# A change to a kernel

A Trainium2 kernel in raw Bass. Each change is traced through the code before it is run; then its result is given, and at the end why.

## The inputs

From the reference program:

~~~python
D_MODEL = 1024
BATCH = 1
SEQ = 1024
DEPTH = 1
CHUNK = 64
HEAD_DIM = 64
NORM_EPS = 1e-6
SB_HEADS = 4
SB_BLOCK = 128
SWA_HEADS = 4
SWA_KV_HEADS = 2
SWA_GROUP = SWA_HEADS // SWA_KV_HEADS
SWA_WINDOW = 128
SWA_WINDOW_CHUNKS = SWA_WINDOW // CHUNK
GLA_HEADS = 4
GLA_DK = 64
GLA_DV = 128
GLA_GATE_RANK = 16
GLA_GATE_TAU = 16.0
SB_W = SB_HEADS * HEAD_DIM
SWA_QW = SWA_HEADS * HEAD_DIM
SWA_KVW = SWA_KV_HEADS * HEAD_DIM
GLA_KW = GLA_HEADS * GLA_DK
GLA_VW = GLA_HEADS * GLA_DV
MIX_W = SB_W + SWA_QW + GLA_VW
IN_SPLITS = (SB_W, SB_W, SB_W, SWA_QW, SWA_KVW, SWA_KVW, GLA_KW, GLA_KW, GLA_VW, GLA_VW, GLA_GATE_RANK)
IN_W = sum(IN_SPLITS)
PEER_HEADS = 8
PEER_KEYS = 128
PEER_EXPERTS = PEER_KEYS * PEER_KEYS
PEER_DQ = 256
PEER_TOPK = 16
PEER_TOKEN_BLOCK = 128
kernel_name = "hybrid_sb_swa_gla_peer_trunk"
F32 = jnp.float32
_drawn_inputs = setup_inputs
def setup_inputs(seed: int = 0) -> dict:
    key = jax.random.key(seed)
    ks = jax.random.split(key, 20)
    n = jax.random.normal
    L, D = DEPTH, D_MODEL
    return {
        "x": n(ks[0], (BATCH, SEQ, D), F32),
        "c": n(ks[1], (BATCH, D), F32),
        "w_ada": n(ks[2], (L, D, 6 * D), F32) * (0.3 * D ** -0.5),
        "b_ada": n(ks[3], (L, 6 * D), F32) * 0.01,
        "g_norm_mix": 1.0 + 0.02 * n(ks[4], (L, D), F32),
        "w_in": n(ks[5], (L, D, IN_W), F32) * D ** -0.5,
        "g_q": 1.0 + 0.02 * n(ks[6], (L, HEAD_DIM), F32),
        "g_k": 1.0 + 0.02 * n(ks[7], (L, HEAD_DIM), F32),
        "sinks": 0.5 * n(ks[8], (L, SWA_HEADS), F32),
        "w_gla_a": n(ks[9], (L, GLA_GATE_RANK, GLA_KW), F32) * GLA_GATE_RANK ** -0.5,
        "b_gla_a": 0.01 * n(ks[10], (L, GLA_KW), F32),
        "g_mix_out": 1.0 + 0.02 * n(ks[11], (L, MIX_W), F32),
        "w_out": n(ks[12], (L, MIX_W, D), F32) * MIX_W ** -0.5,
        "g_norm_ffn": 1.0 + 0.02 * n(ks[13], (L, D), F32),
        "w_peer_q": n(ks[14], (L, D, PEER_HEADS * PEER_DQ), F32) * D ** -0.5,
        "peer_keys": n(ks[15], (L, 2, PEER_KEYS, PEER_DQ // 2), F32) * (PEER_DQ // 2) ** -0.5,
        "peer_u": n(ks[16], (L, PEER_EXPERTS, D), F32) * D ** -0.5,
        "peer_v": n(ks[17], (L, PEER_EXPERTS, D), F32),
    }
def setup_inputs(seed=0):
    import zlib
    import numpy as np
    out = dict(_drawn_inputs(seed))
    spreads = {}
    factors = {'b_ada': 3.414,
     'g_norm_mix': 6.988,
     'g_q': 8.0,
     'g_k': 8.0,
     'sinks': 8.0,
     'w_gla_a': 3.623,
     'b_gla_a': 64.0,
     'g_mix_out': 21.594,
     'g_norm_ffn': 26.198}
    for name, (base, spread) in spreads.items():
        noise = np.random.default_rng([zlib.crc32(name.encode()), seed]).standard_normal(out[name].shape)
        drawn = base * np.exp(spread * noise) if base else spread * noise
        out[name] = __import__('jax').numpy.asarray(drawn.astype(out[name].dtype))
    for name, factor in factors.items():
        out[name] = (out[name] * factor).astype(out[name].dtype)
    return out
~~~

## The kernel

This version passes the check below. Parts that the changes do not touch are left out, as marked.

~~~python
from contextlib import ExitStack
import numpy as np
import concourse.bass as bass
from concourse import mybir
F32 = mybir.dt.float32
F32R = mybir.dt.float32r
U32 = mybir.dt.uint32
ALU = mybir.AluOpType
ACT = mybir.ActivationFunctionType
AX = mybir.AxisListType
LINE = 512
P = 128
T = 1024
NT = T // P
D = 1024
KD = D // P
HALF = 512
EPS = 1e-6
HD = 64
H = 4
# ... lines 21 to 23 left out
RANK = 16
# ... lines 25 to 30 left out
NFM = 8
TMW = 256
NTM = 7
TM_SBV, TM_SWQ, TM_SWK, TM_SWV, TM_GV, TM_GG = 0, 256, 512, 640, 768, 1280
QKG = 6
SWA_ORDER = (0, 2, 1, 3)
NA = 4
NB_TILES = NT - NA
TA = NA * P
TBD = NB_TILES * P
PICKS = P * NA
class Steps:
    def __init__(self, eng, sem):
        self.eng, self.sem, self.n = eng, sem, 0
    def link(self, ins):
        self.n += 1
        ins.then_inc(self.sem, 1)
        self.eng.wait_ge(self.sem, self.n)
TAKEN = []
def recycle(nc):
    nc.clear_and_free_semaphores(list(TAKEN))
# ... lines 52 to 58 left out
def allocators(nc, ctx):
    def sb(name, shape, dt=F32):
        return ctx.enter_context(nc.sbuf_tensor(name, shape, dt, align_bytes=LINE if dt is F32R else 32))
    def ps(name, shape, dt=F32):
        return ctx.enter_context(nc.psum_tensor(name, shape, dt))
    def sem(name):
        TAKEN.append(nc.alloc_semaphore(name))
        return TAKEN[-1]
    return sb, ps, sem
class Norm:
    def __init__(self, nc, ctx, k, src, which, hi, lo, tag):
        sb, ps, sem = allocators(nc, ctx)
        self.nc, self.k, self.src, self.which, self.hi, self.lo = nc, k, src, which, hi, lo
# ... lines 72 to 81 left out
        (self.ssq_ready, self.std_ready, self.rstd_ready, self.normed, self.turned_ready, self.full_ready,
         self.hi_ready, self.lo_ready, self.eps_ready) = map(
            sem, [tag + n for n in ("ssq_ready", "std_ready", "rstd_ready", "normed", "turned_ready", "full_ready",
                                    "hi_ready", "lo_ready", "eps_ready")])
# ... lines 86 to 101 left out
    def split_high(self, act, n):
        act.wait_ge(self.full_ready, n + 1)
        self.nc.scalar.activation(self.columns(self.hi, n), self.full[:, n % 2], ACT.Copy).then_inc(self.hi_ready, 1)
# ... lines 105 to 115 left out
    def modulate(self, dve, n):
        dve.wait_ge(self.turned_ready, n + 1)
        if n >= 2:
            dve.wait_ge(self.lo_ready, n - 1)
# ... lines 120 to 124 left out
    def split_low(self, pool, n):
        pool.wait_ge(self.hi_ready, n + 1)
        self.nc.gpsimd.tensor_tensor(self.columns(self.lo, n), self.full[:, n % 2],
                                     self.columns(self.hi, n).bitcast(F32), ALU.subtract).then_inc(self.lo_ready, 1)
# ... lines 129 to 153 left out
def adaln_and_norm(nc, k, d, constants, hi, lo):
    with ExitStack() as ctx:
        sb, ps, sem = allocators(nc, ctx)
        norm = Norm(nc, ctx, k, d["x"], 0, (hi,), (lo,), "n1_")
# ... lines 158 to 164 left out
        w = sb("w_ada_half", [P, BUF, KD, HALF])
        masked = sb("ada_masked", [P, HJ, P])
        column = sb("ada_column", [P, HJ])
        row = ps("mod_row", [P, BUF, HALF])
        w_in = [sem(f"ada_w_in{b}") for b in range(BUF)]
        const_in, c_in, small_in, c_sig_ready, c_ready, row_ready, row_taken, vec = map(sem, (
# ... lines 171 to 173 left out
        with nc.Block() as block:
            @block.sync
            def _(sp):
                def load_half(i):
                    m, h = halves[i]
                    src = d["w_ada"][:, m * D + h * HALF:m * D + (h + 1) * HALF].rearrange("(k p) n -> p k n", p=P)
# ... lines 180 to 182 left out
                for dst, name in constants:
                    sp.dma_start(dst[:], d[name]).then_inc(const_in, 16)
                for dst, name in ((b_col, "b_ada_col"), (g_col, "g_norm_col")):
                    sp.dma_start(dst[:], d[name]).then_inc(small_in, 16)
                for which, dst in enumerate((k.gate1, k.gate2)):
                    sp.dma_start(dst[:], d["b_gate_rep"][:, which]).then_inc(small_in, 16)
# ... lines 189 to 203 left out
            def _(pe):
                def multiply(i):
                    pe.wait_ge(w_in[i], 16)
                    for kk in range(KD):
                        mm = nc.tensor.matmul(row[:, i], c_rep[:, kk], w[:, i, kk],
                                              start=kk == 0, stop=kk == KD - 1)
# ... lines 210 to 219 left out
            def _(dve):
# ... lines 221 to 228 left out
                def take(i):
                    m, h = halves[i]
                    js = slice(h * HJ, (h + 1) * HJ)
                    dve.wait_ge(row_ready, i + 1)
                    nc.vector.tensor_tensor(masked[:], row[:, i].rearrange("p (j c) -> p j c", j=HJ),
                                            k.ident[:].unsqueeze(1).to_broadcast([P, HJ, P]),
                                            ALU.mult).then_inc(row_taken, 1)
                    dve.wait_ge(row_taken, i + 1)
# ... lines 237 to 252 left out
def project_in(nc, k, d, hi, lo, fm, tm, wide_row):
    with ExitStack() as ctx:
        sb, ps, sem = allocators(nc, ctx)
        raw = sb("w_in_raw", [P, 2, KD * TMW])
        whi = sb("w_in_hi", [P, 2, KD * TMW], F32R)
        wlo = sb("w_in_lo", [P, KD * TMW], F32R)
        out = ps("w_in_out", [P, 2, 2048])
        HJ = KD // 2
        BUFS = 4
        late = [(m, h) for m in (2, 5, 4, 3) for h in range(2)]
        LAST = len(late) * KD
        ada = [raw[:, b // 2, KD * P + b % 2 * HALF:KD * P + (b % 2 + 1) * HALF] for b in range(BUFS)]
        part = [wide_row[:, b * HALF:(b + 1) * HALF] for b in range(2)]
        decay = wide_row[:, 0:2 * NC].rearrange("p (g n) -> p g n", g=2)
        def spare(at):
            return tm[:, :, at:at + P]
        pre, soft, cum = ([spare(at), spare(at + P)] for at in (TM_GV, TM_GV + 2 * P, TM_GG))
        fresh, lr = spare(TM_GG + 2 * P)[:, 0], spare(TM_GG + 3 * P)[0:RANK]
        wa, ba = tm[0:RANK, 0, TM_SBV:TM_SBV + 2 * P], tm[:, 1, TM_SBV:TM_SBV + 2]
        ADD_AT, LOG_AT, SCAN_AT, EXP_AT, SCALE_AT = 3, 5, 9, 10, 11
        assert SCALE_AT <= NFM + 1 + TM_GV // TMW
        def tiles(a):
            return a.rearrange("p (t c) -> p t c", c=P)
        column = k.late_column
        ada_in = [sem(f"late_w_in{b}") for b in range(BUFS)]
# ... lines 278 to 307 stand in the diff
                def load_late(i):
                    m, h = late[i]
                    for kk in range(KD):
                        n = KD * i + kk
                        if n >= BUFS:
                            sp.wait_ge(ada_used, n - BUFS + 1)
                        src = d["w_ada"][kk * P:(kk + 1) * P, m * D + h * HALF:m * D + (h + 1) * HALF]
                        sp.dma_start(ada[n % BUFS], src).then_inc(ada_in[n % BUFS], 16)
# ... lines 316 to 324 stand in the diff
                            sp.dma_start(dst, src).then_inc(gate_in, 16)
                    if 1 <= n <= len(late):
                        load_late(n - 1)
            @block.scalar
            def _(act):
                def logs(g):
                    act.wait_ge(capped, g + 1)
                    s.link(nc.scalar.activation(soft[g], soft[g], ACT.Exp))
                    nc.scalar.activation(soft[g], soft[g], ACT.Ln, bias=1.0).then_inc(soft_ready, 1)
                def exponentials(g):
# ... lines 335 to 337 left out
                    ends = cum[g].rearrange("p t (n c) -> p t n c", c=CHUNK)[:, :, :, CHUNK - 1]
                    nc.scalar.activation(decay[:, g].rearrange("p (t n) -> p t n", t=NT), ends, ACT.Exp,
                                         scale=1.0 / TAU).then_inc(e_ready, 1)
                s = Steps(act, act_vec)
                load_exp_and_ln(nc)
                for n, (kind, j, wide) in enumerate(jobs):
                    act.wait_ge(w_arrived[n % 2], 16 * (n // 2 + 1))
                    if n >= 2:
                        act.wait_ge(done, n - 1)
# ... lines 347 to 353 stand in the diff
                        if n == EXP_AT:
# ... lines 355 to 361 stand in the diff
                def accumulate(i):
                    if i >= 2:
                        dve.wait_ge(row_ready, i - 1)
                    for kk in range(KD):
                        n = KD * i + kk
                        dve.wait_ge(ada_in[n % BUFS], 16 * (n // BUFS + 1))
                        c = k.c_act[:, kk:kk + 1]
                        if kk == 0:
                            last = nc.vector.tensor_scalar(part[i % 2], ada[n % BUFS], c, None, ALU.mult)
# ... lines 371 to 375 left out
                def take(i):
                    m, h = late[i]
                    which, js, at = m // 3, slice(h * HJ, (h + 1) * HJ), slice(h * HALF, (h + 1) * HALF)
                    row = out[:, (i + 1) % 2, 3 * HALF:4 * HALF]
                    dve.wait_ge(row_ready, i + 1)
                    if m in (2, 5):
                        gate = (k.gate1, k.gate2)[which][:, at]
                        nc.vector.tensor_tensor(gate, gate, row, ALU.subtract).then_inc(row_taken, 1)
                    elif m == 3:
                        nc.vector.tensor_tensor(k.shift[:, which, js], k.b_col[:, m, js], row[:, 0:HJ],
                                                ALU.subtract).then_inc(row_taken, 1)
                    else:
                        s.link(nc.vector.tensor_tensor(column[:], k.b_col[:, m, js], row[:, 0:HJ], ALU.subtract))
                        nc.vector.scalar_tensor_tensor(k.scale[:, which, js], column[:], 1.0, k.g_col[:, which, js],
                                                       ALU.add, ALU.mult).then_inc(row_taken, 1)
                def add_bias(g):
                    if g == 0:
                        dve.wait_ge(gate_in, 48)
                    for h in range(2):
                        dve.wait_ge(pre_ready, 2 * g + h + 1)
                        last = nc.vector.tensor_scalar(pre[g][:, h * NA:(h + 1) * NA],
                                                       tiles(out[:, h, 2 * HALF:3 * HALF]),
# ... lines 398 to 407 left out
                def scale_q_and_k(g):
                    dve.wait_ge(e_ready, 3 * g + 3)
                    q, key = tiles(fm[:, 4 + g]), tiles(fm[:, 6 + g])
                    nc.vector.scalar_tensor_tensor(q, q, float(HD) ** -0.5, soft[g], ALU.mult, ALU.mult).then_inc(q_scaled, 1)
                    nc.vector.tensor_tensor(key, key, pre[g], ALU.mult).then_inc(k_scaled, 1)
                for n, (kind, j, wide) in enumerate(jobs):
                    dve.wait_ge(hi_ready, n + 1)
                    if n >= 1:
                        dve.wait_ge(done, n)
# ... lines 417 to 423 stand in the diff
                        accumulate(n)
                    if n in (ADD_AT, ADD_AT + 1):
                        add_bias(n - ADD_AT)
                    for g in range(2):
                        if n == SCAN_AT:
                            accumulate_logs(g)
                        if n == SCALE_AT:
                            scale_q_and_k(g)
# ... lines 432 to 438 stand in the diff
                    m, h = late[i]
                    row = out[:, (i + 1) % 2, 3 * HALF:4 * HALF]
                    pe.wait_ge(ada_used, KD * (i + 1))
                    if i >= 2:
                        pe.wait_ge(row_taken, i - 1)
                    if m in (2, 5):
                        mm = nc.tensor.matmul(row, k.neg_ones[:], part[i % 2], start=True, stop=True)
                    else:
                        for j in range(HJ):
# ... lines 448 to 450 left out
                def gate_rows(g):
                    if g == 0:
                        pe.wait_ge(gate_in, 48)
                        pe.wait_ge(evacuated, 1)
                    for h in range(2):
                        if g:
                            pe.wait_ge(pre_taken, h + 1)
                        nc.tensor.matmul(out[:, h, 2 * HALF:3 * HALF], wa[:, g * P:(g + 1) * P], lr[:, h * NA:(h + 1) * NA],
                                         start=True, stop=True).then_inc(pre_ready, 1)
                for n, (kind, j, wide) in enumerate(jobs):
# ... lines 461 to 474 stand in the diff
                            for i, (a, b) in enumerate(low_weights_last):
# ... lines 476 to 482 stand in the diff
                            at = slice(s * HALF, (s + 1) * HALF)
                            for i, (a, b) in enumerate([(wh, hi), (wh, lo)] * KD + [(wl, hi)] * KD):
                                if s == 0 and i == 2 * KD:
                                    pe.wait_ge(lo_ready, n + 1)
                                kk = i // 2 if i < 2 * KD else i - 2 * KD
                                mm = nc.tensor.matmul(out[0:wide, n % 2, at], a[:, kk], b[:, kk, at],
                                                      start=i == 0, stop=i == 3 * KD - 1)
                            if s == 0 and 1 <= n <= len(late):
                                late_rows(n - 1)
                    mm.then_inc(done, 1)
def stick_breaking(nc, k, d, fm, tm, o, w_out, clear):
    units = [(h, j) for h in range(H) for j in range(NT - 1, -1, -1)]
    REST = slice(H * HD, D)
    SQRT_AT = NT + 1
    SCALE_AT = SQRT_AT + 3
    assert SCALE_AT + 2 * NT <= len(units)
    DEPTH = 3
    def banks(j0):
        a = j0 * P
        return [(x, y) for x, y in ((a, HALF), (max(a, HALF), T)) if x < y]
    with ExitStack() as ctx:
        sb, ps, sem = allocators(nc, ctx)
# ... lines 505 to 515 left out
        out = ps("sb_out", [P, 2, HALF])
# ... lines 517 to 521 left out
        with nc.Block(no_gpsimd_drain=True) as block:
            @block.sync
            def _(sp):
                w_out.load(sp, 0, w_out.first[0])
                clear.part(sp, 1)
                clear.done(sp)
            @block.tensor
            def _(pe):
                def scores(u):
                    h, j = units[u]
                    rows = slice((h % 2) * HD, (h % 2 + 1) * HD)
                    if u >= DEPTH:
                        pe.wait_ge(w_ready, u - DEPTH + 1)
                    for a, b in banks(j):
                        mm = nc.tensor.matmul(z[:, u % DEPTH, a:b], fm[rows, 2 + h // 2, j * P:(j + 1) * P],
                                              fm[rows, h // 2, a:b], start=True, stop=False, skip_group_check=True)
# ... lines 538 to 551 left out
                def values(u):
# ... lines 553 to 556 left out
                    for n in range(NT - 1, j - 1, -1):
                        mm = nc.tensor.matmul(out[:, h % 2, n * HD:(n + 1) * HD], w[:, u % 2, n * P:(n + 1) * P],
                                              tm[:, j, TM_SBV + h * HD:TM_SBV + (h + 1) * HD],
# ... lines 560 to 572 left out
            def _(dve):
# ... lines 574 to 580 left out
                def softplus(u):
                    h, j = units[u]
                    dve.wait_ge(l_ready, u + 1)
                    if u >= 2:
                        dve.wait_ge(logw_ready, u - 1)
                        done = (u - 2) // NT * (NT - 1) + min((u - 2) % NT + 1, NT - 1)
                        dve.wait_ge(run_ready, done)
# ... lines 588 to 591 left out
                def head_out(h):
                    src = out[:, h % 2].rearrange("p (t c) -> p t c", t=NT)
                    at = slice(h * HD, (h + 1) * HD)
# ... lines 595 to 636 left out
            def _(pool):
# ... lines 638 to 643 left out
                def scale(m, part):
                    groups = ((o[:, m, H * HD:2 * H * HD], H, k.mix_gain[:, H * HD:2 * H * HD]),
                              (o[:, m, 2 * H * HD:D], 2 * H, tm[:, m, TM_GG:TM_GG + H * DV]))
                    for a, g0, by in groups:
                        if part == 0:
                            heads = a.rearrange("p (g c) -> p g c", g=H)
                            r = rstd[:, m, g0:g0 + H].unsqueeze(2).to_broadcast(list(heads.shape))
# ... lines 651 to 663 left out
                for u, (h, j) in enumerate(units):
                    if j == 0:
                        extra(u)
                        continue
# ... lines 668 to 670 left out
                    own = slice(j * P, (j + 1) * P)
# ... lines 672 to 682 left out
            def _(act):
# ... lines 684 to 691 left out
                nc.scalar.activation(fm[:, 0:2], fm[:, 0:2], ACT.Copy, scale=float(HD) ** -0.5).then_inc(q_scaled, 1)
                log1p(0)
                log1p(1)
                for u, (h, j) in enumerate(units):
# ... lines 696 to 712 left out
def sliding_window(nc, k, d, tm, o):
    W2 = 2 * P
    with ExitStack() as ctx:
        sb, ps, sem = allocators(nc, ctx)
# ... lines 717 to 729 left out
        raw = ps("sw_raw", [P, H, W2])
# ... lines 731 to 740 left out
        def cols(m):
            return slice(0 if m else P, W2)
        with nc.Block(no_gpsimd_drain=True) as block:
# ... lines 744 to 749 left out
            def _(pool):
                pool.wait_ge(gain_in, 16)
                pool.wait_ge(sig_ready, 1)
                for t in range(NT):
                    part = tm[:, t, TM_GG:TM_GG + H * DV]
# ... lines 755 to 758 left out
            def _(act):
                for j in range(3):
                    act.wait_ge(qk_turned, j + 1)
                    src = (raw if j != 1 else turned)[:].rearrange("p a b -> p (a b)")
                    nc.scalar.activation(qk[:, j], src, ACT.Copy).then_inc(qk_ready, 1)
                nc.scalar.activation(sig[:], tm[:, :, TM_GG:TM_GG + H * DV], ACT.Sigmoid).then_inc(sig_ready, 1)
# ... lines 765 to 778 left out
            def _(dve):
# ... lines 780 to 782 left out
                def finish(m):
# ... lines 784 to 789 left out
                    dst = o[:, m, 256:512].rearrange("p (h c) -> p h c", h=H)
                    src = out[:, b, 0:H * HD].rearrange("p (h c) -> p h c", h=H)
                    nc.vector.tensor_tensor(dst, src, rden[:, b].unsqueeze(2).to_broadcast([P, H, HD]), ALU.mult).then_inc(out_taken, 1)
                for m in range(NT):
# ... lines 794 to 797 left out
                    s.link(nc.vector.scalar_tensor_tensor(logit[:, b, :, cols(m)], raw[:, :, cols(m)],
# ... lines 799 to 810 left out
            def _(pe):
                for j in range(3):
                    dst = (raw if j != 1 else turned)[:].rearrange("p a b -> p (a b)")
                    if j == 2:
                        pe.wait_ge(qk_ready, 1)
                    for t in range(NT):
                        mm = nc.tensor.transpose(dst[:, t * P:(t + 1) * P],
                                                 tm[:, t, TM_SWQ + j * P:TM_SWQ + (j + 1) * P], k.ident[:])
                    mm.then_inc(qk_turned, 1)
                pe.wait_ge(qk_ready, 3)
                def scores(m):
                    if m >= 1:
                        pe.wait_ge(raw_taken, m)
                    for c in range(H):
                        rows = slice(c // 2 * HD, (c // 2 + 1) * HD)
                        keys = slice(max(m - 1, 0) * P, (m + 1) * P)
                        mm = nc.tensor.matmul(raw[:, c, cols(m)], qk[rows, c % 2, m * P:(m + 1) * P], qk[rows, 2, keys],
# ... lines 828 to 838 left out
                def values(m):
# ... lines 840 to 843 left out
                    for c in range(H):
                        for i, (t, half) in enumerate(tiles):
                            v = tm[:, t, TM_SWV + c // 2 * HD:TM_SWV + (c // 2 + 1) * HD]
# ... lines 847 to 856 left out
def gated_linear(nc, k, d, fm, tm, decays, o, clear):
    with ExitStack() as ctx:
        sb, ps, sem = allocators(nc, ctx)
# ... lines 860 to 881 left out
        qk = tm[:, :, TM_SWQ:TM_SWQ + QKG * HD].rearrange("p t (g c) -> p t g c", g=QKG)
        q, key = fm[:, 4:6], fm[:, 6:8]
        with nc.Block() as block:
            @block.sync
            def _(sp):
                for dst, name in ((near, "gla_near"), (gains, "qk_gain_rep")):
                    sp.dma_start(dst[:], d[name]).then_inc(gl_in, 16)
# ... lines 889 to 904 left out
            def _(pe):
# ... lines 906 to 910 left out
                def update(n):
                    rows = slice(n % 2 * CHUNK, (n % 2 + 1) * CHUNK)
                    if n >= 2:
                        pe.wait_ge(state_ready, n - 1)
                    for g in range(2):
                        mm = nc.tensor.matmul(upd[:, n % 2, g], kend[rows, n // 2, g * P:(g + 1) * P],
                                              tm[rows, n // 2, TM_GV + g * 2 * DV:TM_GV + (g + 1) * 2 * DV],
                                              start=True, stop=True)
                    mm.then_inc(upd_ready, 1)
                def scores(m):
                    if m >= 2:
                        pe.wait_ge(att_ready, m - 1)
                    for h in range(H):
                        rows = slice(h % 2 * HD, (h % 2 + 1) * HD)
                        at = slice(m * P, (m + 1) * P)
# ... lines 926 to 928 left out
                def outputs(m):
# ... lines 930 to 933 left out
                    for h in range(H):
                        rows = slice(h % 2 * HD, (h % 2 + 1) * HD)
                        mm = nc.tensor.matmul(out[:, h % 2, h // 2], att[:, m % 2, h % 2, h // 2], tm[:, m, TM_GV + h * DV:TM_GV + (h + 1) * DV],
                                              start=True, stop=False, skip_group_check=True)
                        for n in (2 * m, 2 * m + 1):
                            if n == 0:
                                continue
                            part = slice(n % 2 * CHUNK, (n % 2 + 1) * CHUNK)
# ... lines 942 to 968 left out
            def _(dve):
# ... lines 970 to 980 left out
                def advance(n):
# ... lines 982 to 984 left out
                    for g in range(2):
                        for r in range(2):
                            rows = slice(r * HD, (r + 1) * HD)
# ... lines 988 to 1006 left out
def split_in_place(nc, ctx, name, shape, side="left"):
    start = -(-nc.sbuf_base // LINE) * LINE
    raw = ctx.enter_context(nc.sbuf_tensor(name, shape, F32, side=side, align_bytes=LINE))
    low = nc.alloc_sbuf_tensor_at(name + "_low", shape, F32R, offset=nc.sbuf_top if side == "right" else start)
    return raw, low
class Clear:
# ... lines 1013 to 1015 left out
        sb, _, sem = allocators(nc, ctx)
# ... lines 1017 to 1020 left out
    def part(self, sp, which):
        each = KEYS // (2 * self.PIECES)
        sp.wait_ge(self.zero_ready, 1)
        for piece in range(which * self.PIECES, (which + 1) * self.PIECES):
            dst = self.scratch[piece * each:(piece + 1) * each].rearrange("a i t -> i a t")
            sp.dma_start(dst, self.zeros[:].unsqueeze(1).to_broadcast([P, each, TBD])).then_inc(self.cleared, 16)
    def done(self, sp):
        sp.wait_ge(self.cleared, 16 * 2 * self.PIECES)
class OutWeights:
    def __init__(self, d, first, arrived):
        self.d, self.first, self.arrived = d, first, arrived
    def load(self, sp, half, dst):
        sp.dma_start(dst[:], self.d["w_out"][:, half * HALF:(half + 1) * HALF]
                     .rearrange("(k p) n -> p k n", p=P)).then_inc(self.arrived[half], 16)
def project_out_and_norm(nc, k, d, o, w_out, x1, his, los, load_ahead):
    with ExitStack() as ctx:
        sb, ps, sem = allocators(nc, ctx)
# ... lines 1038 to 1040 left out
        hi = sb("po_hi", [P, 2, KD, P], F32R)
        lo = sb("po_lo", [P, 2, KD, P], F32R)
        second, second_low = split_in_place(nc, ctx, "po_w_second", [P, KD, HALF])
        raw, wlo = (w_out.first[0], second), (w_out.first[1], second_low)
        whi = sb("po_whi", [P, 2, KD, HALF], F32R)
# ... lines 1046 to 1049 left out
        y = ps("po_y", [P, 2, HALF])
        turned2 = ps("po_turned2", [P, KD, P])
        x_in = [sem(f"po_x_in{b}") for b in range(SLOTS)]
        turned_ready, hi_ready, lo_ready, whi_ready, wlo_ready, y_ready, gated_ready, x1_ready, stored, \
# ... lines 1054 to 1067 left out
        with nc.Block(no_gpsimd_drain=True) as block:
            @block.sync
            def _(sp):
                w_out.load(sp, 1, raw[1])
# ... lines 1072 to 1092 left out
            def _(act):
                def split_w(s, q):
                    if q == 0:
                        act.wait_ge(w_out.arrived[s], 16)
                    at = slice(q * KQ, (q + 1) * KQ)
                    nc.scalar.activation(whi[:, s, at], raw[s][:, at], ACT.Copy).then_inc(whi_ready, 1)
                def split_high(t):
# ... lines 1100 to 1102 left out
                    nc.scalar.activation(hi[:, t % 2], turned[:, t % 2], ACT.Copy).then_inc(hi_ready, 1)
# ... lines 1104 to 1131 left out
            def _(dve):
                def split_w(s, q):
                    dve.wait_ge(whi_ready, PIECES * s + q + 1)
                    at = slice(q * KQ, (q + 1) * KQ)
                    nc.vector.tensor_tensor(wlo[s][:, at], raw[s][:, at], whi[:, s, at].bitcast(F32),
                                            ALU.subtract).then_inc(wlo_ready, 1)
                def split_low(t):
# ... lines 1139 to 1141 left out
                    nc.vector.tensor_tensor(lo[:, t % 2], turned[:, t % 2], hi[:, t % 2].bitcast(F32),
                                            ALU.subtract).then_inc(lo_ready, 1)
                def residual(n):
                    s, t = units[n]
                    at = slice(s * HALF, (s + 1) * HALF)
# ... lines 1147 to 1183 left out
            def _(pe):
                def turn(t):
                    if t >= 2:
                        pe.wait_ge(lo_ready, t - 1)
# ... lines 1188 to 1199 left out
                for n, (s, t) in enumerate(units):
                    if s == 0:
                        pe.wait_ge(lo_ready, t + 1)
                    if n >= 2:
                        pe.wait_ge(gated_ready, n - 1)
                    for kk in range(KD):
                        if t == 0 and kk % KQ == 0:
                            pe.wait_ge(wlo_ready, PIECES * s + kk // KQ + 1)
                        for a, b in ((hi, whi[:, s]), (hi, wlo[s]), (lo, whi[:, s])):
                            mm = nc.tensor.matmul(y[:, n % 2], a[:, t % 2, kk], b[:, kk],
                                                  start=kk == 0 and a is hi and b is not wlo[s],
                                                  stop=kk == KD - 1 and a is lo)
# ... lines 1212 to 1221 left out
class Ahead:
    def __init__(self, nc, ctx, d, hi, lo, acts, tag, inputs):
        sb, ps, sem = allocators(nc, ctx)
        self.nc, self.src, self.hi, self.lo, self.acts = nc, d["peer_u"], hi, lo, acts
# ... lines 1226 to 1238 left out
    def load_and_store(self, sp, n, c, more):
# ... lines 1240 to 1243 left out
        dst = self.acts[n] if isinstance(n, int) else self.acts[bass.ds(n, 1)].rearrange("a i t -> (a i) t")
        sp.dma_start(dst, self.out[:, c]).then_inc(self.stored[c], 16)
# ... lines 1246 to 1253 left out
    def split_low(self, dve, n, c, first):
# ... lines 1255 to 1257 left out
        for kk in (slice(0, KD // 2), slice(KD // 2, KD)):
            last = self.nc.vector.scalar_tensor_tensor(self.ulo[:, c, kk], self.uhi[:, c, kk].bitcast(F32), -1.0,
                                                       self.u[:, c, kk], ALU.mult, ALU.add)
        last.then_inc(self.ulo_ready, 1)
    def dots(self, pe, n, c, first):
# ... lines 1263 to 1265 left out
        for kk in range(KD):
# ... lines 1267 to 1270 left out
        for kk in range(KD):
# ... lines 1272 to 1279 left out
class ExpertInputs:
    def __init__(self, nc, ctx, d):
        sem = allocators(nc, ctx)[2]
        def sb(name, shape, dt=F32):
            return ctx.enter_context(nc.sbuf_tensor(name, shape, dt, side="right", align_bytes=LINE if dt is F32R else 32))
# ... lines 1285 to 1305 left out
        for kk in (slice(0, KD // 2), slice(KD // 2, KD)):
# ... lines 1307 to 1309 left out
    def stores_done(self, eng):
        for stored, count in self.stores:
            eng.wait_ge(stored, count)
class RouteInputs:
    def __init__(self, nc, ctx, d):
        sb, ps, sem = allocators(nc, ctx)
        self.d = d
        self.raw, self.keys, self.iota = sb("ro_raw", [P, 2, KD, P]), sb("ro_keys", [P, 2, KEYS]), sb("ro_iota", [P, TOPK])
        self.w_in, self.const_in = nc.alloc_semaphore("ro_w_in"), nc.alloc_semaphore("ro_const_in")
    def load(self, sp):
        sp.dma_start(self.raw[:], self.d["w_peer_q"][0]).then_inc(self.w_in, 16)
        sp.dma_start(self.keys[:], self.d["peer_keys_T"]).then_inc(self.const_in, 16)
        sp.dma_start(self.iota[:], self.d["iota_rep"][:, 0:TOPK]).then_inc(self.const_in, 16)
def route(nc, k, d, hi, lo, sparse, acts, scratch, inputs, stream):
# ... lines 1324 to 1329 left out
    with ExitStack() as ctx:
        sb, ps, sem = allocators(nc, ctx)
# ... lines 1332 to 1336 left out
        before = sb("ro_before", [P, NB_TILES, TOPK])
        dense_place = sb("ro_dense_place", [P, P, NB_TILES], U32)
        raw, keys, iota, w_in, const_in = inputs.raw, inputs.keys, inputs.iota, inputs.w_in, inputs.const_in
        whi = sb("ro_whi", [P, 2, KD, P], F32R)
        wlo = sb("ro_wlo", [P, 2, KD, P], F32R)
# ... lines 1342 to 1370 left out
        with nc.Block(no_gpsimd_drain=True) as block:
            @block.sync
            def _(sp):
# ... lines 1374 to 1377 left out
                sp.wait_ge(lo_ready, 2)
                sp.dma_start(raw[:], d["w_peer_q"][1]).then_inc(w_in, 16)
                chunks(0)
                with sp.Fori(1, PH - 1) as h:
                    sp.wait_ge(lo_ready, 2 * h + 2)
                    sp.dma_start(raw[:], d["w_peer_q"][bass.ds(h + 1, 1)].rearrange("a p b k c -> (a p) b k c")).then_inc(w_in, 16)
# ... lines 1384 to 1394 left out
            def _(pool):
                elements = scratch[:].rearrange("a i t -> (a i t)").unsqueeze(1)
                places = dense_place[:].rearrange("p q t -> p (q t)")
                def split(h, p):
                    pool.wait_ge(hi_ready, 2 * h + p + 1)
                    nc.gpsimd.tensor_tensor(wlo[:, p], raw[:, p], whi[:, p].bitcast(F32),
                                            ALU.subtract).then_inc(lo_ready, 1)
# ... lines 1402 to 1425 left out
            def _(pe):
                pe.wait_ge(const_in, 32)
                def queries(h, p, first):
                    pe.wait_ge(lo_ready, 2 * h + p + 1)
# ... lines 1430 to 1467 left out
            def _(act):
                def split(h, p):
                    act.wait_ge(w_in, 16 * h + 16)
                    nc.scalar.activation(whi[:, p], raw[:, p], ACT.Copy).then_inc(hi_ready, 1)
# ... lines 1472 to 1520 left out
            def _(dve):
# ... lines 1522 to 1550 left out
                def head(h, first, final=False):
                    low = [2 if first else LEAD]
                    def low_half(count=1):
# ... lines 1554 to 1622 left out
                def low_half():
# ... lines 1624 to 1642 left out
def experts(nc, k, d, hi, lo, total, scratch, acts, sparse, x1, result, stream):
# ... lines 1644 to 1646 left out
    HELD = NY // 4
# ... lines 1648 to 1650 left out
    with ExitStack() as ctx:
        sb, ps, sem = allocators(nc, ctx)
# ... lines 1653 to 1656 left out
        whi = sb("ex_whi", [P, 2, 2, TBD], F32R)
        wlo = sb("ex_wlo", [P, 2, 2, TBD], F32R)
# ... lines 1659 to 1687 left out
        with nc.Block(no_gpsimd_drain=True) as block:
# ... lines 1689 to 1786 left out
            def _(act):
# ... lines 1788 to 1800 left out
                def stage(s, b, first, last):
# ... lines 1802 to 1806 left out
                    for c in range(2):
# ... lines 1808 to 1821 left out
                        nc.scalar.activation(whi[:, b, c], dots[:, c], ACT.Copy).then_inc(whi_ready, 1)
# ... lines 1823 to 1827 left out
            def _(dve):
# ... lines 1829 to 1833 left out
                def add(s, n, first):
                    dst = total[:, NA + (HELD + n) // 2, n % 2 * HALF:(n % 2 + 1) * HALF]
                    dve.wait_ge(y_ready, ADDED * s + n + 1)
                    if first:
                        nc.vector.tensor_copy(dst, y[:, n % 2]).then_inc(y_added, 1)
                    else:
                        nc.vector.tensor_tensor(dst, dst, y[:, n % 2], ALU.add).then_inc(y_added, 1)
# ... lines 1841 to 1849 left out
                def low_weights(s, b, c):
                    dve.wait_ge(whi_ready, 2 * s + c + 1)
                    low_part(wlo[:, b, c], whi[:, b, c], dots[:, c]).then_inc(wlo_ready, 1)
# ... lines 1853 to 1929 left out
class Sparse:
    def __init__(self, nc, ctx):
        def sb(name, shape, dt=F32):
            return ctx.enter_context(nc.sbuf_tensor(name, shape, dt, side="right"))
# ... lines 1934 to 1937 left out
def trunk(nc, d, out):
# ... lines 1939 to 1941 left out
    acts = nc.dram_tensor("act_scratch", [KEYS, P, TA], F32)
    with ExitStack() as ctx:
        sb, ps, sem = allocators(nc, ctx)
# ... lines 1945 to 1948 left out
        with ExitStack() as mix:
            def sbm(name, shape, dt=F32):
                return mix.enter_context(nc.sbuf_tensor(name, shape, dt, side="right"))
# ... lines 1952 to 1955 left out
            with ExitStack() as parts:
# ... lines 1957 to 1959 left out
                with ExitStack() as normed:
                    hi, lo = (normed.enter_context(nc.sbuf_tensor(n, [P, KD, T], F32R, side="right", align_bytes=LINE))
                              for n in ("h_hi", "h_lo"))
                    adaln_and_norm(nc, k, d, constants, hi, lo)
                    fm = sbp("fm", [P, NFM, T])
                    tm = sbp("tm", [P, NT, NTM * TMW])
# ... lines 1966 to 1971 left out
                w_out = OutWeights(d, split_in_place(nc, mix, "w_out_first", [P, KD, HALF], "right"), [sem(f"w_out_arrived{s}") for s in range(2)])
# ... lines 1973 to 2048 left out
~~~

## The check

Each version is built for the chip and then run in the instruction-level simulator with its race detector on. The run must end, and the outputs must be finite and agree with the reference within bounds. A version can fail by a data race, a semaphore race, a deadlock, NaN or inf, wrong values, a read of memory that it has not written, or a refusal by the build. The simulator fills memory that was never written with NaN and refuses most reads of bytes that still belong to an earlier tile.

## Change 1, to the kernel above

~~~diff
--- before.py
+++ after.py
@@ -278,30 +278,50 @@
         ada_used, row_ready, row_taken, vec, act_vec = map(sem, (
             "late_w_used", "late_row_ready", "late_row_taken", "late_vec", "gl_act_vec"))
         w_arrived = [sem("w_in_arrived0"), sem("w_in_arrived1")]
+        tile_done = sem("w_in_tile_done")
         hi_ready, lo_ready, done, evacuated, gate_in, pre_ready, pre_taken, capped, soft_ready, cum_ready, e_ready, \
             q_scaled, k_scaled = map(
                 sem, ("w_in_hi_ready", "w_in_lo_ready", "w_in_done", "w_in_evacuated", "gl_gate_in", "gl_pre_ready",
                       "gl_pre_taken", "gl_capped", "gl_soft_ready", "gl_cum_ready", "gl_e_ready", "gl_q_scaled",
                       "gl_k_scaled"))
-        jobs = [("lr", 0, RANK)] + [("fm", j, P) for j in range(NFM)] + [("tm", j, TMW) for j in range(NTM)]
+        PAIRS = NTM // 2
+        jobs = [("lr", 0, RANK)] + [("fm", j, P) for j in range(NFM)] \
+            + [("pair", j, TMW) for j in range(2 * PAIRS)] + [("tm", NTM - 1, TMW)]
+        ACT_JOBS = NFM + 1
+        assert NTM == 2 * PAIRS + 1 and jobs[ACT_JOBS][0] == "pair"
+        turns = list(range(NT // 2, NT)) + list(range(NT // 2))
+        def bank(t):
+            return out[:, t // 4, t % 4 * HALF:(t % 4 + 1) * HALF]
         def source(kind, j):
             if kind == "lr":
                 return d["w_in_lr"]
+            if kind == "pair":
+                return d["w_in_tm"][j // 2 * 2:j // 2 * 2 + 2][:, :, j % 2 * KD // 2 * TMW:(j % 2 + 1) * KD // 2 * TMW] \
+                    .rearrange("j p c -> p j c")
             return d["w_in_fm" if kind == "fm" else "w_in_tm"][j]
-        def evacuate(eng, n, who):
+        def evacuate_act(n):
             kind, j, wide = jobs[n]
-            if (kind == "tm") != bool(who):
-                return
-            eng.wait_ge(done, n + 1)
             if kind == "fm":
+                nc.scalar.wait_ge(done, n + 1)
                 nc.scalar.activation(fm[:, j], out[:, n % 2, 0:T], ACT.Copy).then_inc(evacuated, 1)
             elif kind == "lr":
+                nc.scalar.wait_ge(done, n + 1)
                 nc.scalar.activation(lr, tiles(out[0:RANK, n % 2, 0:T]), ACT.Copy).then_inc(evacuated, 1)
-            else:
-                if j == 0:
-                    eng.wait_ge(evacuated, n)
+        def evacuate_dve(n):
+            kind, j, wide = jobs[n]
+            if kind == "pair" and j % 2:
+                if j == 1:
+                    nc.vector.wait_ge(evacuated, ACT_JOBS)
+                for i, t in enumerate(turns):
+                    if i < NT - 1:
+                        nc.vector.wait_ge(tile_done, (NT - 1) * (j // 2) + i + 1)
+                    else:
+                        nc.vector.wait_ge(done, n + 1)
+                    nc.vector.tensor_copy(tm[:, t, j // 2 * HALF:(j // 2 + 1) * HALF], bank(t)).then_inc(evacuated, 1)
+            elif kind == "tm":
+                nc.vector.wait_ge(done, n + 1)
                 nc.vector.tensor_copy(tm[:, :, j * TMW:(j + 1) * TMW],
-                                      out[:, n % 2].rearrange("p (t c) -> p t c", t=NT)).then_inc(evacuated, 1)
+                                      out[:, 1].rearrange("p (t c) -> p t c", t=NT)).then_inc(evacuated, 1)
         with nc.Block(no_gpsimd_drain=True) as block:
             @block.sync
             def _(sp):
@@ -316,9 +336,12 @@
                 for n, (kind, j, wide) in enumerate(jobs):
                     if n >= 2:
                         sp.wait_ge(lo_ready, n - 1)
-                    if kind == "tm":
+                    if n >= ACT_JOBS:
                         sp.wait_ge(ada_used, LAST)
-                    sp.dma_start(raw[:, n % 2, 0:KD * wide], source(kind, j)).then_inc(w_arrived[n % 2], 16)
+                    dst = raw[:, n % 2, 0:KD * wide]
+                    if kind == "pair":
+                        dst = dst.rearrange("p (j c) -> p j c", j=2)
+                    sp.dma_start(dst, source(kind, j)).then_inc(w_arrived[n % 2], 16)
                     if n == 1:
                         for dst, name in ((wa, "w_gla_a"), (ba, "b_gla_col"), (fresh, "chunk_fresh")):
                             src = d[name][:, 0:P] if dst is fresh else d[name]
@@ -347,7 +370,7 @@
                     nc.scalar.activation(whi[:, n % 2, 0:KD * wide], raw[:, n % 2, 0:KD * wide],
                                          ACT.Copy).then_inc(hi_ready, 1)
                     if n >= 1:
-                        evacuate(act, n - 1, 0)
+                        evacuate_act(n - 1)
                     for g in range(2):
                         if n == LOG_AT:
                             logs(g)
@@ -355,7 +378,6 @@
                             if g == 0:
                                 act.wait_ge(row_ready, len(late))
                             exponentials(g)
-                evacuate(act, len(jobs) - 1, 0)
             @block.vector
             def _(dve):
                 s = Steps(dve, vec)
@@ -417,7 +439,7 @@
                     nc.vector.tensor_tensor(wlo[:, 0:KD * wide], raw[:, n % 2, 0:KD * wide],
                                             whi[:, n % 2, 0:KD * wide].bitcast(F32), ALU.subtract).then_inc(lo_ready, 1)
                     if n >= 1:
-                        evacuate(dve, n - 1, 1)
+                        evacuate_dve(n - 1)
                     if 2 <= n < len(late) + 2:
                         take(n - 2)
                     if n < len(late):
@@ -432,7 +454,7 @@
                     if n == SCALE_AT:
                         dve.wait_ge(q_scaled, 2)
                         dve.wait_ge(k_scaled, 2)
-                evacuate(dve, len(jobs) - 1, 1)
+                evacuate_dve(len(jobs) - 1)
             @block.tensor
             def _(pe):
                 def late_rows(i):
@@ -461,14 +483,42 @@
                     if n in (ADD_AT, ADD_AT + 1):
                         gate_rows(n - ADD_AT)
                     pe.wait_ge(hi_ready, n + 1)
-                    if kind == "tm":
-                        pe.wait_ge(row_taken, min(n - 2, len(late)))
+                    if n == ACT_JOBS:
                         pe.wait_ge(pre_taken, 4)
-                    if n >= 2:
+                    if 2 <= n <= ACT_JOBS:
                         pe.wait_ge(evacuated, n - 1)
+                    if kind == "pair":
+                        wh = whi[:, n % 2].rearrange("p (j k c) -> p k j c", j=2, c=TMW)
+                        wl = wlo[:].rearrange("p (j k c) -> p k j c", j=2, c=TMW)
+                        low_half, last_half = KD // 2 * (j % 2), j % 2 == 1
+                        for i, t in enumerate(turns):
+                            at = slice(t * P, (t + 1) * P)
+                            if n == ACT_JOBS and t == NT - 1:
+                                pe.wait_ge(row_taken, len(late) - 1)
+                            if n == ACT_JOBS and t == 0:
+                                pe.wait_ge(evacuated, ACT_JOBS)
+                                pe.wait_ge(row_taken, len(late))
+                            if j and not last_half:
+                                pe.wait_ge(evacuated, ACT_JOBS + NT * (j // 2 - 1) + i + 1)
+                            for kk in range(KD // 2):
+                                for a in (hi, lo):
+                                    nc.tensor.matmul(bank(t), a[:, low_half + kk, at], wh[:, kk],
+                                                     start=not last_half and kk == 0 and a is hi, stop=False)
+                        pe.wait_ge(lo_ready, n + 1)
+                        for i, t in enumerate(turns):
+                            at = slice(t * P, (t + 1) * P)
+                            for kk in range(KD // 2):
+                                mm = nc.tensor.matmul(bank(t), hi[:, low_half + kk, at], wl[:, kk], start=False,
+                                                      stop=last_half and kk == KD // 2 - 1)
+                            if i == NT - 1:
+                                mm.then_inc(done, 1)
+                            elif last_half:
+                                mm.then_inc(tile_done, 1)
+                        continue
                     wh = whi[:, n % 2, 0:KD * wide].rearrange("p (k c) -> p k c", k=KD)
                     wl = wlo[:, 0:KD * wide].rearrange("p (k c) -> p k c", k=KD)
                     if kind == "tm":
+                        pe.wait_ge(evacuated, ACT_JOBS + NT * PAIRS - NT // 2)
                         for t in range(NT):
                             at = slice(t * P, (t + 1) * P)
                             low_weights_last = [(hi, wh), (lo, wh)] * KD + [(hi, wl)] * KD
@@ -476,7 +526,7 @@
                                 if t == 0 and i == 2 * KD:
                                     pe.wait_ge(lo_ready, n + 1)
                                 kk = i // 2 if i < 2 * KD else i - 2 * KD
-                                mm = nc.tensor.matmul(out[:, n % 2, t * TMW:(t + 1) * TMW], a[:, kk, at], b[:, kk],
+                                mm = nc.tensor.matmul(out[:, 1, t * TMW:(t + 1) * TMW], a[:, kk, at], b[:, kk],
                                                       start=i == 0, stop=i == 3 * KD - 1)
                     else:
                         for s in range(2):
~~~

### Trace

1. Hunks, in order.
 - Setup: adds semaphore `tile_done`; jobs become 0 lr, 1..8 fm, 9..14 pair (j=0..5), 15 tm (j=6); adds `turns` = 4,5,6,7,0,1,2,3 and `bank(t)`, one of the eight banks of `out`; splits `evacuate` by engine.
 - Sync: the `ada_used` wait moves to `n >= ACT_JOBS` (9); the pair destination is viewed as [P,2,1024].
 - Scalar: calls `evacuate_act(n - 1)`; the tail call goes.
 - Vector: calls `evacuate_dve` in the loop and at the tail.
 - Tensor waits: `row_taken` and `evacuated` waits change; a pair branch is added.
 - tm branch: new wait, and the output is fixed to `out[:, 1]`.

2. Is the pair source the right half? `j % 2 * KD // 2 * TMW` evaluates left to right: 0 for even j and 8//2*256 = 1024 for odd; the end is 1024 or 16//2*256 = 2048. For j=3 the matrices are 2:4 and columns 1024:2048, that is k 4..7 of w_in_tm 2 and 3. The shape is [2,P,1024] turned to [P,2,1024], and the destination `"p (j c)"` with j=2 has the same shape. Dim 0 stays the partition on the SBUF side. The allocation of `w_in_tm` is not printed; the old `[j]` copy into [P,2048] fits [7,P,2048].

3. Does the view of the weights agree? `"p (j k c) -> p k j c"` splits 2048 into 2*4*256; `wh[:, kk]` is [P,2,256], 512 moving columns. `low_half` is 0 or 4, so `hi[:, low_half + kk, at]` pairs the right contraction rows. Is a 3-D moving operand against a 2-D output accepted? `gate_rows` already sends `lr[:, h * NA:(h + 1) * NA]`, [16,4,128], into a 512-wide slice, so that form builds. Output is 512 fp32, exactly one bank.

4. Flags. For each tile, `start` is true only for even j, kk=0, `a is hi`: one start per bank per pair. Then 7 more products in phase one, 4 in the low phase, and 12 in the odd job, the last with `stop`. That gives 8 k values times three products. The PSUM page of the Trainium skill says a start clears bits over the whole bank; each bank holds only its own tile here, so interleaving eight open groups harms none.

5. Entry to job 9, bank by bank. Job 7 used `out[:,1,0:T]`, banks 4 and 5; job 8 used banks 0 and 1. Gate rows used 2 and 6; late row i uses bank 7 for even i (i=6 last) and bank 3 for odd (i=7 last).
 - t=4,5: `evacuated` >= 8 means jobs 0..7 are copied out.
 - t=6: `pre_taken` 4.
 - t=7: `row_taken` >= 7 covers take(6).
 - t=0..3: `evacuated` 9 and `row_taken` 8 cover job 8 and take(7).
 Every bank is freed before its start. Meanwhile take(7) reads bank 3 and ACT reads 0 and 1, while the PE is in 4..7.

6. Can job 9 block? DVE n=9 waits hi_ready 10 and done 9, writes wlo, then runs take(7), whose row_ready 8 came during job 8. ACT n=9 splits, then copies job 8 out on done 9. Both precede anything that needs job 9's `done`, so the PE is released.

7. Counts of `done`. A pair job increments it only at i=7 of the low phase, then `continue` skips the trailing increment; each job gives one. `tile_done` rises 7 per odd job: 7, 14, 21. DVE waits 7*(j//2)+i+1: 1..7, 8..14, 15..21, with i=7 on `done`. These agree. The loop's own `done >= n` wait already holds DVE back, which costs overlap only.

8. Could `evacuated` be met by a mixture of ACT and DVE increments? ACT gives 9. DVE's first comes at n=11 in `evacuate_dve(10)`, after `wait_ge(evacuated, ACT_JOBS)`. So from 10 upward all are DVE's, in order. Job 11 (j=2), tile i waits 9+0+i+1 = 10..17; job 13 waits 18..25; both match the turn order. DVE reads bank 5 while the PE restarts bank 4, a different bank.

9. Cycle at job 11? The PE needs hi_ready 12, then evacuated 10. DVE n=11 needs hi_ready 12 and done 11, given at the end of job 10. ACT n=11 needs done 10 and the load; the load needs lo_ready 10. No edge returns to job 11. Job 13 has the same pattern with larger counts.

10. Buffers. whi[n%2] is rewritten after done n-1, so job n-2 is finished. wlo is single, rewritten after done n; the PE reads it only past `lo_ready` n+1. All 2048 columns are written for a pair, since wide = 256. raw is reloaded after lo_ready n-1, and that subtraction was itself behind hi_ready.

11. Job 15. It waits 9+24-4 = 29; pair 2 contributes 26..33, and 29 is its fourth copy, t=7. Banks 4..7 are then free, and `out[:, 1]` is those banks. The remaining DVE copies read banks 0..3. Two tiles share a bank, t=0 then t=1, but the first group is complete before the second start. Final copy: done 16, columns 1536:1792, from `out[:, 1]`, the same half.

12. Scratch inside tm. Pair 0 writes columns 0:512 at DVE n=11, over wa and ba, last used at n=4. Pair 1 writes 512:1024 at n=13, over `pre` (768:1024). Pair 2 writes 1024:1536 at n=15, over `soft` and `cum`. The last overwrites `fresh` and `lr`. `scale_q_and_k` runs at n=11 after e_ready 6, and the loop waits q_scaled and k_scaled 2 before going on. Pair 1 lands two trips later, so the earlier column coverage does not reach live scratch.

13. Does scaling still see copied-out fm? The removed `j == 0` wait covered 9 at n=10. The new one sits in `evacuate_dve(10)` at n=11, which precedes the SCALE_AT branch in the same trip. fm tiles 4..7 are jobs 5..8, all covered.

14. Removed tail on ACT: job 15 is tm, so the old call returned at once. `exponentials` at n=10 still waits row_ready 8 before decay overwrites the wide row. ACT does nothing with later PSUM. `tile_done` goes through `sem`, hence TAKEN and the recycle; the total number of live semaphores is not printed.

15. Weighing. No fault surfaced in banks, counts, flags or layout. The riskiest new access is job 11 restarting bank 4 while DVE copies its neighbours; `pe.wait_ge(evacuated, ACT_JOBS + NT * (j // 2 - 1) + i + 1)` closes it. What remains is the unprinted shape of `w_in_tm`. The forecast is a pass.

Verdict before the run: it passes the check (chance of passing: 91 in 100).

### Result

The version passed the check. It also gave the right result on a Trainium2 chip.

## Why change 1 passed

A near version failed with a data race:

~~~text
PsumBankConflict: PSUM bank conflict (core 0): PE WRITE(w_in_out) and the earlier DVE READ(w_in_out) both use PSUM bank 7, partitions 0-31, and nothing orders them: the earlier instruction is DVE instruction #185 and engine PE is only synchronized with DVE instructions through #184.
Prior Instruction I-948 : DVE TensorTensor wait:S[late_row_ready]>=7 out=[dt.float32@shift_set+8:[[16, 128], [1, 4]]] in=[dt.float32@b_col_set+24:[[48, 128], [1, 4]], dt.float32@w_in_out_set+3584:[[4096, 128], [1, 4]]] op=AluOpType.subtract  update:S[late_row_taken]++1
[cut]
~~~

From that version to this one:

~~~diff
--- before.py
+++ after.py
@@ -494,8 +494,10 @@
                         for i, t in enumerate(turns):
                             at = slice(t * P, (t + 1) * P)
+                            if n == ACT_JOBS and t == NT - 1:
+                                pe.wait_ge(row_taken, len(late) - 1)
                             if n == ACT_JOBS and t == 0:
                                 pe.wait_ge(evacuated, ACT_JOBS)
                                 pe.wait_ge(row_taken, len(late))
-                            elif j and not last_half:
+                            if j and not last_half:
                                 pe.wait_ge(evacuated, ACT_JOBS + NT * (j // 2 - 1) + i + 1)
                             for kk in range(KD // 2):
~~~

The easiest place to break is the entry to job 9, where the pair branch first opens all eight banks. `late_rows` puts row i in `out[:, (i + 1) % 2, 3 * HALF:4 * HALF]`, so i=6 stands in bank 7 and i=7 in bank 3. Job 9 starts bank 7 at t=7, its fourth turn. `pe.wait_ge(row_taken, len(late) - 1)` makes PE wait for 7, which `take(6)` supplies. The wait for 8 comes only at t=0, one turn later.

The near version lacks the wait for 7. Its message names the reader: the DVE subtract with `late_row_ready >= 7`, reading offset 3584 = 2048 + 1536, bank 7, and updating `late_row_taken`. That is `take(6)`. PE was synchronized only through DVE #184 and the read is #185. The `elif` turned `if` changes nothing at job 9, since j is 0 there.

The earlier kernel was protected by `pe.wait_ge(row_taken, min(n - 2, len(late)))`, which is 7 at n=9. This change removes that line, so the new wait replaces it.

The deciding rule is in the message and the PSUM page of the Trainium skill: two engines on one bank and quadrant need an order between them. The full version passed in the simulator and gave the right result on a chip. The near version on a chip: not run.

The trace in hindsight. Step 5 decided it: it walked the banks at job 9 and closed bank 7 with "`row_taken` >= 7 covers take(6)", exactly the wait that the near version lacks. Recounted: 8+4+12 = 24 products per tile, `tile_done` 7, 14, 21, `evacuated` 10..17 and 18..25, then 29 as pair 2's fourth copy.

Step 15 ranked job 11's bank 4 as the riskiest access, while the failure shown lies at job 9's bank 7. Step 2 rested on the unprinted shape of `w_in_tm`, and step 14 left the number of live semaphores open. The build and the correct result settle both doubts for this version.

To carry over. When a change spreads a job's matmuls over more PSUM banks and reorders the tiles, list for each bank its last reader on another engine, and check that the semaphore value PE waits for before that bank's first write includes that reader's increment.
